# A change to a kernel

A Trainium2 kernel in Tile. Each change is traced through the code before it is run; then its result is given, and at the end why.

## The reference

~~~python
import math
import jax, jax.numpy as jnp
from jax import lax
import numpy as np
D_MODEL = 1024
BATCH = 1
SEQ = 1024
DEPTH = 1
CHUNK = 64
LEFT_CHUNKS = 8
BAND = (LEFT_CHUNKS + 1) * CHUNK
Q_BLOCK = 128
EPS = 1e-6
NEG = -1e30
A_HEADS = 8
A_HEAD_DIM = 64
A_WIDTH = A_HEADS * A_HEAD_DIM
REL_CLIP = 128
B_HEADS = 4
B_HEAD_DIM = 64
B_V_DIM = 2 * B_HEAD_DIM
B_QK_WIDTH = B_HEADS * 2 * B_HEAD_DIM
B_WIDTH = B_HEADS * B_V_DIM
T5_BUCKETS = 32
T5_MAX_DIST = 128
N_BRANCH = 2
D_FF = 2816
MIX_IN = 3 * A_WIDTH + 2 * B_QK_WIDTH + B_WIDTH + N_BRANCH * D_MODEL
SPLITS = list(np.cumsum([A_WIDTH, A_WIDTH, A_WIDTH, B_QK_WIDTH, B_QK_WIDTH, B_WIDTH]).tolist())
kernel_name = "hybrid_chunk_band_diff_attn_gated_macaron"
def rms_norm(x, g):
    xf = x.astype(jnp.float32)
    y = xf * lax.rsqrt(jnp.mean(xf * xf, axis=-1, keepdims=True) + EPS)
    return (y * g.astype(jnp.float32)).astype(x.dtype)
def swiglu_ffn(x, w_in, w_out):
    gate, up = jnp.split(x @ w_in, 2, axis=-1)
    return (jax.nn.silu(gate) * up) @ w_out
def t5_bucket(rel):
    nb = T5_BUCKETS // 2
    ret = jnp.where(rel > 0, nb, 0)
    n = jnp.abs(rel)
    max_exact = nb // 2
    nf = jnp.maximum(n, 1).astype(jnp.float32)
    large = max_exact + (jnp.log(nf / max_exact) / math.log(T5_MAX_DIST / max_exact)
                         * (nb - max_exact)).astype(jnp.int32)
    large = jnp.minimum(large, nb - 1)
    return ret + jnp.where(n < max_exact, n, large)
def chunked_band_attention(q, k, v, rel_table):
    b, s, h, d = q.shape
    nc = s // CHUNK
    qc = q.reshape(b, nc, CHUNK, h, d)
    pad = ((0, 0), (LEFT_CHUNKS * CHUNK, 0), (0, 0), (0, 0))
    kp = jnp.pad(k, pad).reshape(b, nc + LEFT_CHUNKS, CHUNK, h, d)
    vp = jnp.pad(v, pad).reshape(b, nc + LEFT_CHUNKS, CHUNK, h, d)
    kb = jnp.concatenate([kp[:, i:i + nc] for i in range(LEFT_CHUNKS + 1)], axis=2)
    vb = jnp.concatenate([vp[:, i:i + nc] for i in range(LEFT_CHUNKS + 1)], axis=2)
    sc = jnp.einsum('bcqhd,bckhd->bhcqk', qc, kb).astype(jnp.float32) * (d ** -0.5)
    qi = jnp.arange(CHUNK)[:, None]
    kj = jnp.arange(BAND)[None, :]
    rel = kj - LEFT_CHUNKS * CHUNK - qi
    bias = rel_table[:, jnp.clip(rel, -REL_CLIP, REL_CLIP) + REL_CLIP]
    sc = sc + bias[:, None].astype(jnp.float32)
    key_pos = (jnp.arange(nc)[:, None] - LEFT_CHUNKS) * CHUNK + jnp.arange(BAND)[None, :]
    sc = jnp.where((key_pos >= 0)[None, None, :, None, :], sc, NEG)
    p = jax.nn.softmax(sc, axis=-1).astype(v.dtype)
    o = jnp.einsum('bhcqk,bckhd->bcqhd', p, vb)
    return o.reshape(b, s, h * d)
def diff_attention(q, k, v, t5_table, lam, lambda_init, subln_g):
    b, s, h, _, d = q.shape
    nqb = s // Q_BLOCK
    qblocks = q.reshape(b, nqb, Q_BLOCK, h, 2, d).transpose(1, 0, 2, 3, 4, 5)
    key_pos = jnp.arange(s)
    key_chunk = key_pos // CHUNK
    scale = d ** -0.5
    def block(args):
        qblk, bi = args
        q_pos = bi * Q_BLOCK + jnp.arange(Q_BLOCK)
        sc = jnp.einsum('bqhrd,bkhrd->bhrqk', qblk, k).astype(jnp.float32) * scale
        bias = t5_table[:, t5_bucket(key_pos[None, :] - q_pos[:, None])]
        sc = sc + bias[None, :, None].astype(jnp.float32)
        allowed = key_chunk[None, :] <= (q_pos // CHUNK)[:, None]
        sc = jnp.where(allowed, sc, NEG)
        p = jax.nn.softmax(sc, axis=-1)
        attn = p[:, :, 0] - lam * p[:, :, 1]
        return jnp.einsum('bhqk,bkhe->bqhe', attn.astype(v.dtype), v)
    o = lax.map(block, (qblocks, jnp.arange(nqb)))
    o = o.transpose(1, 0, 2, 3, 4).reshape(b, s, h, 2 * d)
    o = rms_norm(o, subln_g) * (1.0 - lambda_init)
    return o.reshape(b, s, h * 2 * d)
def setup_inputs(seed: int = 0) -> dict:
    key = jax.random.key(seed)
    ks = jax.random.split(key, 24)
    def dense(k, shape, fan_in):
        return jax.random.normal(k, shape, jnp.float32) * (fan_in ** -0.5)
    def gain(k, shape):
        return 1.0 + 0.05 * jax.random.normal(k, shape, jnp.float32)
    L = DEPTH
    return {
        "x": jax.random.normal(ks[0], (BATCH, SEQ, D_MODEL), jnp.float32),
        "ffn1_norm": gain(ks[1], (L, D_MODEL)),
        "ffn1_w_in": dense(ks[2], (L, D_MODEL, 2 * D_FF), D_MODEL),
        "ffn1_w_out": dense(ks[3], (L, D_FF, D_MODEL), D_FF),
        "mix_norm": gain(ks[4], (L, D_MODEL)),
        "w_mix_in": dense(ks[5], (L, D_MODEL, MIX_IN), D_MODEL),
        "b_gate": 0.02 * jax.random.normal(ks[6], (L, N_BRANCH * D_MODEL), jnp.float32),
        "rel_bias_a": 0.1 * jax.random.normal(ks[7], (L, A_HEADS, 2 * REL_CLIP + 1), jnp.float32),
        "lambda_q1": 0.1 * jax.random.normal(ks[8], (L, B_HEAD_DIM), jnp.float32),
        "lambda_k1": 0.1 * jax.random.normal(ks[9], (L, B_HEAD_DIM), jnp.float32),
        "lambda_q2": 0.1 * jax.random.normal(ks[10], (L, B_HEAD_DIM), jnp.float32),
        "lambda_k2": 0.1 * jax.random.normal(ks[11], (L, B_HEAD_DIM), jnp.float32),
        "subln_g": gain(ks[12], (L, B_V_DIM)),
        "t5_bias": 0.1 * jax.random.normal(ks[13], (B_HEADS, T5_BUCKETS), jnp.float32),
        "w_branch_a": dense(ks[14], (L, A_WIDTH, D_MODEL), A_WIDTH),
        "w_branch_b": dense(ks[15], (L, B_WIDTH, D_MODEL), B_WIDTH),
        "w_o": dense(ks[16], (L, D_MODEL, D_MODEL), D_MODEL),
        "ffn2_norm": gain(ks[17], (L, D_MODEL)),
        "ffn2_w_in": dense(ks[18], (L, D_MODEL, 2 * D_FF), D_MODEL),
        "ffn2_w_out": dense(ks[19], (L, D_FF, D_MODEL), D_FF),
        "final_norm": gain(ks[20], (D_MODEL,)),
    }
def reference(x, ffn1_norm, ffn1_w_in, ffn1_w_out, mix_norm, w_mix_in, b_gate, rel_bias_a,
              lambda_q1, lambda_k1, lambda_q2, lambda_k2, subln_g, t5_bias,
              w_branch_a, w_branch_b, w_o, ffn2_norm, ffn2_w_in, ffn2_w_out, final_norm):
    b, s, _ = x.shape
    for li in range(DEPTH):
        x = x + 0.5 * swiglu_ffn(rms_norm(x, ffn1_norm[li]), ffn1_w_in[li], ffn1_w_out[li])
        u = rms_norm(x, mix_norm[li])
        proj = u @ w_mix_in[li]
        q_a, k_a, v_a, q_b, k_b, v_b, gate_logits = jnp.split(proj, SPLITS, axis=-1)
        y_a = chunked_band_attention(q_a.reshape(b, s, A_HEADS, A_HEAD_DIM),
                                     k_a.reshape(b, s, A_HEADS, A_HEAD_DIM),
                                     v_a.reshape(b, s, A_HEADS, A_HEAD_DIM),
                                     rel_bias_a[li])
        lambda_init = 0.8 - 0.6 * math.exp(-0.3 * li)
        lam = (jnp.exp(jnp.sum(lambda_q1[li].astype(jnp.float32) * lambda_k1[li].astype(jnp.float32)))
               - jnp.exp(jnp.sum(lambda_q2[li].astype(jnp.float32) * lambda_k2[li].astype(jnp.float32)))
               + lambda_init)
        y_b = diff_attention(q_b.reshape(b, s, B_HEADS, 2, B_HEAD_DIM),
                             k_b.reshape(b, s, B_HEADS, 2, B_HEAD_DIM),
                             v_b.reshape(b, s, B_HEADS, B_V_DIM),
                             t5_bias, lam, lambda_init, subln_g[li])
        g_a, g_b = jnp.split(jax.nn.sigmoid(gate_logits + b_gate[li]), 2, axis=-1)
        merged = g_a * (y_a @ w_branch_a[li]) + g_b * (y_b @ w_branch_b[li])
        x = x + merged @ w_o[li]
        x = x + 0.5 * swiglu_ffn(rms_norm(x, ffn2_norm[li]), ffn2_w_in[li], ffn2_w_out[li])
    return rms_norm(x, final_norm)
_drawn_inputs = setup_inputs
def setup_inputs(seed=0):
    import zlib
    import numpy as np
    out = dict(_drawn_inputs(seed))
    spreads = {}
    factors = {'b_gate': 8.0,
     'rel_bias_a': 8.0,
     'lambda_k1': 8.0,
     'lambda_q2': 8.0,
     'subln_g': 3.158,
     't5_bias': 2.675,
     'ffn2_norm': 3.146}
    for name, (base, spread) in spreads.items():
        noise = np.random.default_rng([zlib.crc32(name.encode()), seed]).standard_normal(out[name].shape)
        drawn = base * np.exp(spread * noise) if base else spread * noise
        out[name] = __import__('jax').numpy.asarray(drawn.astype(out[name].dtype))
    for name, factor in factors.items():
        out[name] = (out[name] * factor).astype(out[name].dtype)
    return out
~~~

## The kernel

This version passes the check below. Parts that the changes do not touch are left out, as marked.

~~~python
import math
from contextlib import ExitStack
import concourse.bass as bass
import concourse.tile as tile
from concourse import mybir
from concourse.masks import make_identity
from concourse._compat import with_exitstack
F32 = mybir.dt.float32
F32R = mybir.dt.float32r
AF = mybir.ActivationFunctionType
ALU = mybir.AluOpType
PSUM = bass.MemoryType.PSUM
DRAM = bass.MemoryType.DRAM
P = 128
S = 1024
D = 1024
NT = S // P
KT = D // P
HALF = 512
FF = 2816
NF = FF // P
NK = NF // 2
A_HEADS, A_DIM = 8, 64
B_HEADS, B_DIM = 4, 64
REL_CLIP = 128
EPS = 1e-6
BIG = 1e30
LAMBDA_INIT = 0.8 - 0.6 * math.exp(0.0)
QA, KA, VA, QB, KB, VB, GATE = 0, 512, 1024, 1536, 2048, 2560, 3072
# ... lines 30 to 32 left out
    (-7, -7, 7), (-6, -6, 6), (-5, -5, 5), (-4, -4, 4), (-3, -3, 3),
    (-2, -2, 2), (-1, -1, 1), (0, 0, 0), (1, 1, 17), (2, 2, 18), (3, 3, 19),
    (4, 4, 20), (5, 5, 21), (6, 6, 22), (7, 7, 23), (8, 11, 24),
    (12, 15, 25), (16, 22, 26), (23, 31, 27), (32, 45, 28), (46, 128, 29),
]
RAW, WU, TF, TT = 10, 10, 10, 3
WA = 640
EA = 768
WB = 1024
HEADS = 5
SKEW = 32
EB = 1152
@with_exitstack
def hybrid_layer_kernel(ctx, tc, x, ffn1_norm, ffn1_w_in, ffn1_w_out, mix_norm, w_mix_in,
                        b_gate, rel_bias_a, lambda_q1, lambda_k1, lambda_q2, lambda_k2,
                        subln_g, t5_bias, w_branch_a, w_branch_b, w_o, ffn2_norm,
                        ffn2_w_in, ffn2_w_out, final_norm, out):
    nc = tc.nc
    x, out = x[0], out[0]
    w_mix = w_mix_in[0]
    const = ctx.enter_context(tc.tile_pool(name="const", bufs=1))
    small = ctx.enter_context(tc.tile_pool(name="small", bufs=4))
    sb = ctx.enter_context(tc.tile_pool(name="sb", bufs=1))
    dram = ctx.enter_context(tc.tile_pool(name="dram", bufs=1, space=DRAM))
    def big(shape, name, dtype=F32R):
        return sb.tile(shape, dtype, tag="big", bufs=14, name=name)
    def raw_tile(shape, name="raw", dtype=F32):
        return sb.tile(shape, dtype, tag="raw", bufs=RAW, name=name)
    def unit(shape, name="unit"):
        return sb.tile(shape, F32R, tag="w", bufs=WU, name=name)
    def temp(shape, name="temp"):
        return sb.tile(shape, F32, tag="f", bufs=TF, name=name)
    def wtemp(shape, name, dtype=F32):
        return sb.tile(shape, dtype, tag="t", bufs=TT, name=name)
    def branch_unit(shape, name):
        return wtemp(shape, name, F32R)
    ident = const.tile([P, P], F32, name="ident")
    make_identity(nc, ident)
    junk = const.tile([P, D], mybir.dt.bfloat16, name="junk")
    neg_half = const.tile([P, 1], F32, name="neg_half")
    nc.vector.memset(neg_half, -0.5)
    def split(src, hi, lo, scale=None, on_pool=False):
        if scale is None:
            nc.scalar.copy(out=hi, in_=src)
        else:
            nc.scalar.activation(out=hi, in_=src, func=AF.Copy, scale=scale)
        h = hi.bitcast(F32)
        if scale is None:
            (nc.gpsimd if on_pool else nc.vector).tensor_tensor(out=lo, in0=src, in1=h, op=ALU.subtract)
        else:
            nc.vector.scalar_tensor_tensor(out=lo, in0=src, scalar=scale, in1=h,
                                           op0=ALU.mult, op1=ALU.subtract)
    def split_units(src, make=unit, on_pool=False):
        hi, lo = (make(list(src.shape), n) for n in ("whi", "wlo"))
        split(src, hi, lo, on_pool=on_pool)
        return hi, lo
    def add(out_, a, b, op=ALU.add):
        nc.vector.tensor_tensor(out=out_, in0=a, in1=b, op=op)
    def w_cols(w, c0, n, k0=0, nk=KT):
        return w.rearrange("(k p) f -> p k f", p=P)[:, k0:k0 + nk, c0:c0 + n]
    def load(src, tile_):
        nc.sync.dma_start(out=tile_, in_=src)
        return tile_
    def move(eng, dst, src):
        eng.dma_start(out=dst.bitcast(F32), in_=src.bitcast(F32))
    def mm3(ps, a, b, first, last, shared=False):
        nc.tensor.matmul(ps, a[0], b[0], start=first, stop=False, skip_group_check=shared)
        nc.tensor.matmul(ps, a[0], b[1], start=False, stop=False, skip_group_check=shared)
        nc.tensor.matmul(ps, a[1], b[0], start=False, stop=last, skip_group_check=shared)
    def load_gain(g, eng=nc.gpsimd):
        t = sb.tile([P, D], F32, tag="gain", bufs=1, name="gain")
        eng.dma_start(out=t, in_=g.partition_broadcast(P))
        return t
    def rsqrt(v, tag="r", bufs=4):
        r = small.tile([P, 1], F32, tag=tag, bufs=bufs, name="r")
        nc.gpsimd.tensor_tensor(out=r, in0=v, in1=neg_half, op=ALU.pow)
        return r
    def halves(xt):
        return [xt[:, :HALF], xt[:, HALF:]]
    def store_rows(dst, xt):
        for d in range(2):
            nc.sync.dma_start(out=dst[:, d * HALF:(d + 1) * HALF], in_=xt[d])
    PRODUCTS = (("A11", "B11", "q"), ("S1", "T1", "r"), ("A12", "B21", "s"), ("S2", "T2", "q"),
                ("S4", "B22", "r"), ("S3", "T3", "q"), ("A22", "N4", "q"))
    U_OPS = ("A11", "A12", "S1", "S2", "S3", "S4", "A22")
    def new_u(names):
        return {n: tuple(big([P, 4, HALF], f"{n}{c}") for c in "hl") for n in names}
    class Row:
        def __init__(self, x):
            self.x, self.ssq = x, small.tile([P, 2], F32, tag="rsq", bufs=10, name="rsq")
        def take(self, d=None):
            c = slice(0, D) if d is None else slice(d * HALF, (d + 1) * HALF)
            nc.scalar.activation(out=junk[:, :c.stop - c.start], in_=self.x[:, c], func=AF.Square, scale=D ** -0.5,
                                 accum_out=self.ssq[:, d or 0:(d or 0) + 1])
        def scale(self, gain):
            v = small.tile([P, 1], F32, tag="v", name="v")
            nc.vector.tensor_scalar(out=v, in0=self.ssq[:, 0:1], scalar1=EPS, scalar2=None, op0=ALU.add)
            nc.vector.scalar_tensor_tensor(out=self.x, in0=self.x, scalar=rsqrt(v), in1=gain,
                                           op0=ALU.mult, op1=ALU.mult)
        def take_right(self, gain):
            self.take(1)
            r = self.x[:, HALF:]
            add(r, r, gain[:, HALF:], ALU.mult)
        def scale_halves(self, gain):
            v = small.tile([P, 1], F32, tag="v", name="v")
            nc.vector.scalar_tensor_tensor(out=v, in0=self.ssq[:, 0:1], scalar=EPS, in1=self.ssq[:, 1:2],
                                           op0=ALU.add, op1=ALU.add)
            r = rsqrt(v)
            left, right = halves(self.x)
            nc.scalar.activation(out=right, in_=right, func=AF.Copy, scale=r)
            nc.vector.scalar_tensor_tensor(out=left, in0=left, scalar=r, in1=gain[:, :HALF],
                                           op0=ALU.mult, op1=ALU.mult)
    def put(u, name, t, rows, ps):
        tr = ps.tile([P, 4, P], F32, tag="tr", bufs=2, name="tr")
        for k in range(4):
            nc.tensor.transpose(tr[:, k, :], rows[:, k * P:(k + 1) * P], ident)
        split(tr, *(v[:, :, t * P:(t + 1) * P] for v in u[name]))
    def norm0(t, row0, u, ps):
        for d, name in enumerate(("A11", "A12")):
            put(u, name, t, halves(row0.x)[d], ps)
    def norm1a(t, row0, row1, u, ps):
        (a11, a12), (a21, a22) = halves(row0.x), halves(row1.x)
        s1 = temp([P, HALF], "s1")
        add(s1, a21, a22)
        add(a21, a11, a21, ALU.subtract)
        put(u, "S1", t, s1, ps)
        add(a11, s1, a11, ALU.subtract)
        add(a12, a12, a11, ALU.subtract)
        put(u, "S2", t, a11, ps)
        put(u, "S4", t, a12, ps)
    def norm1b(t, row1, u, ps):
        put(u, "S3", t, halves(row1.x)[0], ps)
        put(u, "A22", t, halves(row1.x)[1], ps)
    def weight_ops(blocks, shape):
        t = {}
        def diff(name, a, b):
            t[name] = wtemp(shape, name)
            add(t[name], a, b, ALU.subtract)
            return t[name]
        def get(name):
            if name == "T1":
                diff("T1", blocks["B12"], blocks["B11"])
            elif name == "T2":
                diff("T2", blocks["B22"], t["T1"])
            elif name == "T3":
                diff("T3", blocks["B22"], blocks["B12"])
            elif name == "N4":
                diff("N4", blocks["B21"], t["T2"])
            return split_units(t[name] if name in t else blocks[name])
        return get
    class Combine:
        def __init__(self, ps, shape, sink):
            self.ps, self.shape, self.sink, self.held, self.chains = ps, shape, sink, {}, {}
            self.spill = False
        def acc(self, m):
            name = "p" if self.spill and m == 0 else PRODUCTS[m][2]
            first = name not in self.chains
            if first:
                n = math.prod(self.shape[1:])
                full = self.ps.tile([P, HALF], F32, tag="mm", bufs=6, name="prod")[:, :n]
                self.chains[name] = (full if len(self.shape) == 2 else
                                     full.rearrange("p (a b) -> p a b", a=self.shape[1]))
            return self.chains[name], first
        def after(self, m, p):
            def hold(name):
                self.held[name] = temp(self.shape, name)
                nc.scalar.copy(out=self.held[name], in_=p)
            def give(name, th, blk):
                h = self.held[name]
                add(h, p, h)
                self.sink(th, blk, h)
# ... lines 204 to 222 left out
    def flush():
        while later:
            later.pop()()
    class Pair:
        def __init__(self, w, c1, c2, u, ps, sink, spill=False):
            self.w, self.c, self.u = w, (c1, c2), u
            self.sums = Combine(ps, [P, HALF], sink)
            self.todo = list(range(len(PRODUCTS)))
            self.spill = spill
            self.sums.spill = spill
        def product(self, m, get):
            an, bn, _ = PRODUCTS[m]
            w = get(bn)
            acc, first = self.sums.acc(m)
            for k in range(4):
                mm3(acc, [v[:, k, :] for v in w], [v[:, k, :] for v in self.u[an]],
                    first and k == 0, k == 3, not first)
            self.sums.after(m, acc)
        def load(self, n):
            return load(w_cols(self.w, self.c[n], P), raw_tile([P, KT, P]))
        def head(self):
            r1 = self.load(0)
            get = weight_ops({"B11": r1[:, :4], "B21": r1[:, 4:]}, [P, 4, P])
            for m in (0, 2):
                self.product(m, get)
                self.todo.remove(m)
        def rest(self):
            r1, r2 = (self.load(n) for n in range(2))
            get = weight_ops({"B11": r1[:, :4], "B21": r1[:, 4:], "B12": r2[:, :4], "B22": r2[:, 4:]},
                             [P, 4, P])
            for n, m in enumerate(self.todo[:-1]):
                self.product(m, get)
                if n == 0:
                    flush()
            later.append(lambda: self.product(self.todo[-1], get))
    def run_all(gen):
        for _ in gen:
            pass
    def ffn_in(w_in, u, ps, extra=None):
        silu, hid = [], {}
        def put(name, i, src):
            nc.sync.dma_start(out=h_ops[name][i], in_=src)
# ... lines 265 to 310 left out
    OUT = {"P1": ("A11", "B11", "q", 0, 0), "P2": ("A12", "B21", "s", 0, 0), "P3": ("S4", "B22", "r", 0, 1),
           "P4": ("A22", "N4", "q", 1, 0), "P5": ("S1", "T1", "r", 1, 1), "P6": ("S2", "T2", "q", 0, 1),
           "P7": ("S3", "T3", "q", 1, 1)}
    FFN_ORDER = ("P1", "P5", "P6", "P3", "P7", "P2", "P4")
    WO_ORDER = ("P1", "P2", "P6", "P5", "P3", "P7", "P4")
    FFN_LOADS = {(0, 0): (("B11", 0, 8),), (0, 1): (("B11", 8, 11), ("B12", 0, 4)),
# ... lines 317 to 319 left out
    WO_LOADS = {(0, 0): (("B11", 0, 4), ("B21", 0, 4), ("B12", 0, 4), ("B22", 0, 4))}
    def out_projection(w_out, operand, order, loads, scale, x_src, x_dst, ps,
# ... lines 322 to 327 left out
        def load_block(name, i0, i1):
            n = 2 if name == "B11" else 4
            for j0 in range(i0, i1, n):
                r = min(n, i1 - j0)
                b = raw_tile([P, 2, HALF], name) if n == 2 else big([P, 4, HALF], name, F32)
                nc.sync.dma_start(out=b[:, :r], in_=wv[int(name[1]) - 1][
                    :, j0:j0 + r, (int(name[2]) - 1) * HALF:int(name[2]) * HALF])
                for i in range(r):
                    blocks[name, j0 + i] = b[:, i, :]
# ... lines 337 to 349 left out
        def prepare(th, dh):
            for t in range(4):
                if th:
                    whole[t] = whole[t] or raw_tile([P, D], "xc")
                    rows[1][t] = halves(whole[t])
                elif t % 2 == 0 and rows[0][t][1 - dh] is None:
                    xu = big([P, 2, 2, HALF], "x", F32)
                    for n in range(4):
                        rows[0][t + n // 2][n % 2] = xu[:, n // 2, n % 2, :]
                load(x_src[4 * th + t][:, dh * HALF:(dh + 1) * HALF], rows[th][t][dh])
        for m, name in enumerate(order):
# ... lines 361 to 363 left out
            if first:
                banks[chain] = [ps.tile([P, HALF], F32, tag=tag, bufs=n, name="po") for tag, n in
# ... lines 366 to 393 left out
            if done:
                complete.add((th, dh))
                if th:
                    (mid if dh else late)(whole)
                elif (0, 1 - dh) in complete and not last:
                    early()
    def drams(n, shape, name, dtype=F32):
        return [dram.tile(shape, dtype, name=f"{name}{i}") for i in range(n)]
    def stored(name, i, c=slice(0, HALF)):
        if name != "A11":
            return load(h_ops[name][i][:, c], temp([P, c.stop - c.start], "ha"))
        if i % 4 == 0:
            stored.tile = big([P, 4, HALF], "ha", F32)
        return load(h_ops[name][i], stored.tile[:, i % 4, :])
    def renorm(x_dst, gain, u, ps, projection, extra_heads=0):
        row0, row1 = [], []
        def early():
            u.update(new_u(("A11", "A12")))
            for t in range(4):
                row0.append(Row(load(x_dst[t], raw_tile([P, D], "xt"))))
            for t in range(4):
                row0[t].take()
                row0[t].scale(gain)
                norm0(t, row0[t], u, ps)
        def mid(rows):
            for t in range(4):
                row1.append(Row(rows[t]))
                nc.sync.dma_start(out=x_dst[4 + t][:, HALF:], in_=rows[t][:, HALF:])
                row1[t].take_right(gain)
        def late(rows):
            u.update(new_u(("S1", "S2", "S4")))
            for t in range(4):
                nc.sync.dma_start(out=x_dst[4 + t][:, :HALF], in_=rows[t][:, :HALF])
                row1[t].take(0)
                row1[t].scale_halves(gain)
                for _ in range(1 + extra_heads * (t == 0)):
                    next(projection, None)
                norm1a(t, row0[t], row1[t], u, ps)
            next(projection, None)
            u.update(new_u(("S3", "A22")))
            for t in range(4):
                norm1b(t, row1[t], u, ps)
        return early, mid, late
    h_ops = {n: drams(NK, [P, HALF], f"h{n}") for n in U_OPS}
    x_part = drams(NT, [P, D], "xp")
    x_mid = drams(NT, [P, D], "xm")
    x_mix = drams(NT, [P, D], "xx")
    q_d = drams(8, [2, P, S], "q", F32R)
    k_d = drams(8, [2, P, S], "k", F32R)
    v_d = drams(2, [S, 2 * HALF], "v", F32R)
    g_d = drams(2 * KT, [P, S], "g")
    ta_d = drams(KT, [P, S], "ta")
    diag_a = dram.tile([A_HEADS, SKEW, EA], F32, name="diag_a")
    diag_b = dram.tile([B_HEADS, SKEW, EB], F32, name="diag_b")
    rows = lambda a: [a[t * P:(t + 1) * P, :] for t in range(NT)]
    gsub = const.tile([P, 1], F32, name="gsub")
    bg = const.tile([P, 16], F32, name="bg")
    neg_lam = const.tile([P, 1], F32, name="neg_lam")
    lams = []
    def setup(ps):
        def stage(shape, name):
            return sb.tile(shape, F32, tag="gain", bufs=1, name=name)
        def negate(dst, src):
            nc.gpsimd.tensor_scalar(out=dst, in0=src, scalar1=-1.0, scalar2=None, op0=ALU.mult)
        for q, k in ((lambda_q1, lambda_k1), (lambda_q2, lambda_k2)):
            qk = []
            for v in (q, k):
                vt = small.tile([P, B_DIM], F32, tag="lv", bufs=2, name="lv")
                nc.gpsimd.dma_start(out=vt, in_=v[0].partition_broadcast(P))
                qk.append(vt)
            dot = small.tile([P, 1], F32, tag="dot", name="dot")
            nc.vector.tensor_tensor_reduce(out=qk[0], in0=qk[0], in1=qk[1], scale=1.0, scalar=0.0,
                                           op0=ALU.mult, op1=ALU.add, accum_out=dot)
            lams.append(dot)
        nc.gpsimd.dma_start(out=gsub, in_=subln_g[0].rearrange("(p o) -> p o", o=1))
        nc.gpsimd.tensor_scalar(out=gsub, in0=gsub, scalar1=1.0 - LAMBDA_INIT, scalar2=None, op0=ALU.mult)
        bg_rows = stage([16, P], "bg_rows")
        nc.gpsimd.dma_start(out=bg_rows, in_=b_gate[0].rearrange("(j p) -> j p", p=P))
        trb = ps.tile([P, 4, P], F32, tag="tr", bufs=2, name="trb")
        nc.tensor.transpose(trb[:, 0, :16], bg_rows, ident[:16, :16])
        nc.vector.tensor_copy(out=bg, in_=trb[:, 0, :16])
        def spread(src, heads, n):
            return bass.AP(src.tensor, src.offset, [[n, heads], [0, P // heads], [1, n]])
        def write_rows(diag, heads, length, src, e0, e1):
            r = P // heads
            for c in range(SKEW // r):
                nc.gpsimd.dma_start(out=diag[:, c * r:(c + 1) * r, e0:e1], in_=src)
        yield
        ea = stage([P, EA], "ea")
        n_clip = EA - (2 * REL_CLIP + 1)
        nc.gpsimd.dma_start(out=ea[:, n_clip:], in_=spread(rel_bias_a[0], A_HEADS, 2 * REL_CLIP + 1))
        negate(ea[:, n_clip:], ea[:, n_clip:])
        nc.gpsimd.tensor_copy(out=ea[:, :n_clip], in_=ea[:, n_clip:n_clip + 1].to_broadcast([P, n_clip]))
        write_rows(diag_a, A_HEADS, EA, ea, 0, EA)
        yield
        tb = small.tile([P, 32], F32, tag="tb", bufs=1, name="tb")
        nc.gpsimd.dma_start(out=tb, in_=spread(t5_bias, B_HEADS, 32))
        for e0, e1 in ((0, EB - HALF), (EB - HALF, EB)):
            eb = stage([P, EB - HALF], "eb")
            for lo, hi, b in T5_RUNS:
                i0, i1 = max(lo + 1023, e0), min(hi + 1024, e1)
                if i0 < i1:
                    negate(eb[:, i0 - e0:i1 - e0], tb[:, b:b + 1].to_broadcast([P, i1 - i0]))
            write_rows(diag_b, B_HEADS, EB, eb[:, :e1 - e0], e0, e1)
            yield
    with tc.tile_pool(name="ps1", bufs=1, space=PSUM) as ps:
# ... lines 500 to 519 left out
        def project_v(br, c0):
# ... lines 521 to 524 left out
            def make_sink(a):
                def sink(th, blk, ap):
                    for s in range(2):
                        o = sb.tile([P, HALF], F32R, tag="f", bufs=TF, name="vo")
# ... lines 529 to 540 left out
            for ms in ((0, 1), (2, 3), (4, 5), (6,)):
                ops = {}
                for a in range(2):
                    for m in ms:
# ... lines 545 to 548 left out
                        for s in range(2):
                            c = slice((2 * a + s) * P, (2 * a + s + 1) * P)
                            for k in range(4):
                                mm3(acc[:, s, :], [v[:, k, c] for v in u2[an]],
                                    [v[:, k % 2, :] for v in ops[m][k // 2]],
                                    first and s == 0 and k == 0, k == 3, not (first and s == 0))
                        ch[a].after(m, acc)
        def qk_sink(n):
            def sink(th, blk, ap):
                hi = sb.tile([P, HALF], F32R, tag="f", bufs=TF, name="qkh")
                own = (th, blk) != (1, 0)
                lo = ap if own else temp([P, HALF], "qkl")
                split(ap, hi, lo, scale=-0.125 if blk == 0 else None)
                lo = lo.bitcast(F32R)
                for c, v in enumerate((hi, lo)):
                    move(nc.sync, (k_d if blk else q_d)[n][c, :, th * HALF:(th + 1) * HALF], v)
            return sink
        def gate_sink(j):
            def sink(th, blk, ap):
                dst = ap if (th, blk) != (1, 0) else temp([P, HALF], "sig")
                nc.scalar.activation(out=dst, in_=ap, func=AF.Sigmoid, bias=bg[:, KT * blk + j:KT * blk + j + 1])
                nc.sync.dma_start(out=g_d[KT * blk + j][:, th * HALF:(th + 1) * HALF], in_=dst)
            return sink
        def mixer_in():
            pairs = []
            for n in range(8):
                q0, k0 = (QA, KA) if n < 4 else (QB, KB)
                pairs.append(Pair(w_mix, q0 + (n % 4) * P, k0 + (n % 4) * P, u2, ps, qk_sink(n)))
            pairs += [Pair(w_mix, GATE + j * P, GATE + D + j * P, u2, ps, gate_sink(j), j < 2) for j in range(KT)]
            for p in pairs[8:15]:
                p.head()
                yield
            for n, p in enumerate(pairs[10:15] + pairs[8:10] + pairs[:8] + pairs[15:]):
                p.rest()
                if n in (10, 11):
                    flush()
                    project_v(n - 10, (VA, VB)[n - 10])
        gain = load_gain(mix_norm[0])
        mix = mixer_in()
        out_projection(ffn1_w_out[0], stored, FFN_ORDER, FFN_LOADS, 0.5, rows(x), x_mid, ps,
                       *renorm(x_mid, gain, u2, ps, mix, 2))
        run_all(mix)
        flush()
    ys = []
    with tc.tile_pool(name="ps2", bufs=1, space=PSUM) as ps:
        e1, e2 = (small.tile([P, 1], F32, tag="le", bufs=2, name="le") for _ in range(2))
        nc.scalar.activation(out=e1, in_=lams[0], func=AF.Exp)
        nc.scalar.activation(out=e2, in_=lams[1], func=AF.Exp)
        nc.vector.tensor_tensor(out=e2, in0=e2, in1=e1, op=ALU.subtract)
        nc.vector.tensor_scalar(out=neg_lam, in0=e2, scalar1=-LAMBDA_INIT, scalar2=None, op0=ALU.add)
        def load_qkv(n):
            qs, ks, kl = (big([P, 2, S], name) for name in ("qs", "ks", "kl"))
            for c in range(2):
                half = slice(64 * c, 64 * c + 64)
                move(nc.sync, qs[half], q_d[n][c].rearrange("(h p) s -> p h s", p=64))
                for v, kt in enumerate((ks, kl)):
                    move(nc.sync, kt[half], k_d[n][v].rearrange("(h p) s -> p h s", p=64))
            vt = big([P, NT, 256], "vt")
            move(nc.sync, vt, v_d[n // 4].rearrange("(t p) c -> p t c", p=P)[:, :, (n % 4) * 256:(n % 4 + 1) * 256])
            return qs, ks, kl, vt
        def scores(qkv, h, i, k0, w):
            qs, ks, kl, _ = qkv
            n = 1 if w <= HALF else 2
            wc = w // n
            sc = ps.tile([P, 2, HALF], F32, tag="sc", bufs=2, name="sc")
            c = slice(i * P, (i + 1) * P)
            for m in range(n):
                kc = slice(k0 + m * wc, k0 + (m + 1) * wc)
                nc.tensor.matmul(sc[:, m, :wc], qs[:, h, c], ks[:, h, kc], start=True, stop=False)
                nc.tensor.matmul(sc[:, m, :wc], qs[:, h, c], kl[:, h, kc], start=False, stop=True)
            return sc[:, :n, :wc], n
        def softmax(sc, n, nb, dst, rs):
            mn = small.tile([P, 1], F32, tag="mn", name="mn")
            d3 = dst.rearrange("p (n w) -> p n w", n=n)
            nc.vector.tensor_tensor_reduce(out=d3, in0=sc, in1=nb.rearrange("p (n w) -> p n w", n=n),
                                           scale=1.0, scalar=3e38, op0=ALU.add, op1=ALU.min, accum_out=mn)
            nc.scalar.activation(out=dst, in_=dst, func=AF.Exp, bias=mn, scale=-1.0, accum_out=rs)
        def transpose_p(blocks):
            pt = ps.tile([P, 4, P], F32, tag="pt", bufs=2, name="pt")
            for b, p in enumerate(blocks):
                nc.tensor.transpose(pt[:, b, :], p, ident)
            return split_units(pt[:, :len(blocks), :].rearrange("p b q -> p (b q)"))
        def bias_rows(dst, diag, h, length, w):
            nc.gpsimd.memset(dst[:64, w - 64:], BIG)
            if diag is diag_a:
                nc.gpsimd.memset(dst[64:, :64], BIG)
            for p in range(0, P, SKEW):
                c0, c1 = (0, w - 64) if p < 64 else (64 if diag is diag_a else 0, w)
                nc.sync.dma_start(out=dst[p:p + SKEW, c0:c1],
                                  in_=bass.AP(diag.tensor, diag.offset + h * SKEW * length + P - 1 - p + c0,
                                              [[length - 1, SKEW], [1, c1 - c0]]))
        def run(jobs, filler=None):
            live = []
            for step, job in enumerate(list(jobs) + [None] * 4):
                for g in [job] + live[::-1] if job else live[::-1]:
                    next(g, None)
                live = (live + [job] if job else live)[-4:]
        def jobs_a(pr):
            ctx_ = {}
            def job(sb_, h):
                if not ctx_:
                    ctx_["qkv"] = load_qkv(pr)
                    ctx_["y"] = big([P, 2, S], "y")
                    ys.append(ctx_["y"])
                    ctx_["nb"] = big([P, 2, S], "nb", F32)
                    for hh in range(2):
                        bias_rows(ctx_["nb"][:, hh, :WA], diag_a, 2 * pr + hh, EA, WA)
                qkv, y, nb = (ctx_[n] for n in ("qkv", "y", "nb"))
                vt = qkv[3]
                i0, i1 = 2 * sb_, 2 * sb_ + 1
                first = [max(0, i - 4) for i in (i0, i1)]
                slots = [(kb, s) for kb in range(first[1], i0 + 1) for s in range(2)]
                if first[0] < first[1]:
                    slots.append((first[0], 0))
                slots.append((i1, 1))
                pms = []
                for s, i in enumerate((i0, i1)):
                    w = (i - first[s] + 1) * P
                    sc, n = scores(qkv, h, i, first[s] * P, w)
                    pm = raw_tile([P, D], "pm")[:, :w]
                    rs = small.tile([P, 1], F32, tag="rs", name="rs")
                    softmax(sc, n, nb[:, h, WA - w:WA], pm, rs)
                    ri = small.tile([P, 1], F32, tag="ri", name="ri")
                    nc.vector.reciprocal(out=ri, in_=rs)
                    nc.gpsimd.tensor_tensor(out=pm, in0=pm, in1=ri.to_broadcast([P, w]), op=ALU.mult)
                    pms.append(pm)
                yield
                yield
                pts = []
                for u0 in range(0, len(slots), 4):
                    pts.append(transpose_p([pms[s][:, (kb - first[s]) * P:(kb - first[s] + 1) * P]
                                            for kb, s in slots[u0:u0 + 4]]))
                yield
                pv = ps.tile([P, 256], F32, tag="pv", bufs=2, name="pv")
                b = 0
                while b < len(slots):
                    kb, s = slots[b]
                    nq = 2 if b + 1 < len(slots) and slots[b + 1][0] == kb else 1
                    o = (b % 4) * P
                    for c in range(2):
                        nc.tensor.matmul(pv[:, s * P:(s + nq) * P], vt[:, kb, 128 * h:128 * h + 128],
                                         pts[b // 4][c][:, o:o + nq * P], start=(b == 0 and c == 0),
                                         stop=(b + nq == len(slots) and c == 1))
                    b += nq
                if h == 0:
                    ctx_["ysum"] = temp([P, 256], "ysum")
                ysum = ctx_["ysum"]
                rh, rl = slice(64 * h, 64 * h + 64), slice(64 - 64 * h, 128 - 64 * h)
                nc.scalar.copy(out=ysum[rh, :], in_=pv[rl, :])
                nc.vector.tensor_tensor(out=ysum[rh, :], in0=pv[rh, :], in1=ysum[rh, :], op=ALU.add)
                if h == 1:
                    c = slice(sb_ * 256, (sb_ + 1) * 256)
                    split(ysum, y[:, 0, c], y[:, 1, c], on_pool=True)
            return [job(sb_, h) for sb_ in range(4) for h in range(2)]
        def branch_a():
            for jj in range(KT // 2):
                wr = load(w_cols(w_branch_a[0], jj * 256, 256, 0, 4), sb.tile([P, 4, 256], F32, tag="gain", bufs=1, name="wa"))
                for j in (2 * jj, 2 * jj + 1):
                    w = split_units(wr[:, :, (j % 2) * P:(j % 2 + 1) * P], branch_unit)
                    for n in range(2):
                        c = slice(n * HALF, (n + 1) * HALF)
                        gl = load(g_d[j][:, c], temp([P, HALF], "gl"))
                        pb = ps.tile([P, HALF], F32, tag="pv", bufs=2, name="pb")
                        for k in range(4):
                            mm3(pb, [v[:, k, :] for v in w], [ys[k][:, v, c] for v in range(2)], k == 0, k == 3)
                        nc.vector.tensor_tensor(out=gl, in0=pb, in1=gl, op=ALU.mult)
                        nc.sync.dma_start(out=ta_d[j][:, c], in_=gl)
                        yield
        def jobs_b(hb, filler):
            ctx_ = {}
            def job(i):
                if not ctx_:
                    ctx_["qkv"] = load_qkv(4 + hb)
                    ctx_["y"] = big([P, 2, S], "y")
                    ys.append(ctx_["y"])
                    if hb % 2 == 0:
                        nbs.append(big([P, 2, S], "nb", F32))
                        for hh in range(2):
                            bias_rows(nbs[-1][:, hh, :], diag_b, hb + hh, EB, WB)
                    ctx_["nb"] = nbs[-1][:, hb % 2, :]
                qkv, y, nb = (ctx_[n] for n in ("qkv", "y", "nb"))
                vt = qkv[3]
                w = (i + 1) * P
                pr, rs = [], []
                for r in range(2):
                    sc, n = scores(qkv, r, i, 0, w)
                    pm = raw_tile([P, WB], "pm")[:, :w]
                    s_ = small.tile([P, 1], F32, tag="rs", name="rs")
                    softmax(sc, n, nb[:, WB - w:], pm, s_)
                    pr.append(pm)
                    rs.append(s_)
                r1, r2 = (small.tile([P, 1], F32, tag="ri", name="ri") for _ in range(2))
                nc.vector.reciprocal(out=r1, in_=rs[0])
                nc.vector.reciprocal(out=r2, in_=rs[1])
                nc.vector.scalar_tensor_tensor(out=r2, in0=r2, scalar=neg_lam, in1=rs[0],
                                               op0=ALU.mult, op1=ALU.mult)
                nc.vector.scalar_tensor_tensor(out=pr[0], in0=pr[1], scalar=r2, in1=pr[0],
                                               op0=ALU.mult, op1=ALU.add)
                yield
                yield
                pts = []
                for b0 in range(0, i + 1, 4):
                    pts.append(transpose_p([pr[0][:, b * P:(b + 1) * P] for b in range(b0, min(b0 + 4, i + 1))]))
                due[0] += 0.5
                while due[0] >= 1:
                    due[0] -= 1
                    next(filler, None)
                yield
                pv = ps.tile([P, 256], F32, tag="pv", bufs=2, name="pv")
                for kb in range(i + 1):
                    c = slice((kb % 4) * P, (kb % 4 + 1) * P)
                    pt = pts[kb // 4]
                    nc.tensor.matmul(pv, pt[0][:, c], vt[:, kb, :], start=kb == 0, stop=False)
                    nc.tensor.matmul(pv[:, 0:P], pt[1][:, c], vt[:, kb, 0:P], start=False, stop=kb == i)
                o1 = temp([P, P], "o1")
                nc.scalar.activation(out=o1, in_=pv[:, P:], func=AF.Copy, scale=r1)
                o2 = temp([P, P], "o2")
                nc.scalar.activation(out=o2, in_=pv[:, :P], func=AF.Copy, scale=r1)
                nc.gpsimd.tensor_tensor(out=o1, in0=o1, in1=o2, op=ALU.add)
                sq = temp([P, P], "sq")
                v = small.tile([P, 1], F32, tag="v", name="v")
                nc.vector.tensor_tensor_reduce(out=sq, in0=o1, in1=o1, scale=1.0 / P, scalar=EPS,
                                               op0=ALU.mult, op1=ALU.add, accum_out=v)
                dg = small.tile([P, P], F32, tag="dg", bufs=2, name="dg")
                nc.gpsimd.tensor_tensor(out=dg, in0=ident, in1=rsqrt(v).to_broadcast([P, P]), op=ALU.mult)
                yield
                tr = ps.tile([P, 4, P], F32, tag="pt", bufs=2, name="try")
                nc.tensor.matmul(tr[:, 0, :], o1, dg, start=True, stop=True)
                c = slice(i * P, (i + 1) * P)
                split(tr[:, 0, :], y[:, 0, c], y[:, 1, c], scale=gsub)
            return [job(i) for i in range(NT)]
        jobs, nbs = [], []
        for pr in range(4):
            jobs += jobs_a(pr)
        filler = branch_a()
        due = [0]
        for hb in range(4):
            jobs += jobs_b(hb, filler)
        run(jobs)
        for _ in filler:
            pass
    with tc.tile_pool(name="ps3", bufs=1, space=PSUM) as ps:
        mo = {n: big([P, 4, HALF], f"m{n}", F32) for n in U_OPS}
        for jj in range(KT // 2):
            wr = load(w_cols(w_branch_b[0], jj * 256, 256, 0, 4), raw_tile([P, 4, 256]))
            for odd in range(2):
                j = 2 * jj + odd
                w = split_units(wr[:, :, odd * P:(odd + 1) * P], branch_unit)
                for th in range(2):
                    c = slice(th * HALF, (th + 1) * HALF)
                    gl = load(g_d[KT + j][:, c], temp([P, HALF], "gl"))
                    ta = load(ta_d[j][:, c], temp([P, HALF], "tA"))
                    pb = ps.tile([P, HALF], F32, tag="mm", bufs=6, name="pb")
                    for k in range(4):
                        mm3(pb, [v[:, k, :] for v in w], [ys[4 + k][:, v, c] for v in range(2)], k == 0, k == 3)
                    nc.vector.tensor_tensor(out=gl, in0=pb, in1=gl, op=ALU.mult)
                    if (odd, th) == (0, 1):
                        a21 = ta
                    else:
                        m = mo["A12" if odd and not th else "A22" if odd else "A11"][:, jj, :]
                    add(a21 if (odd, th) == (0, 1) else m, gl, ta)
            a11, a12, a22, s1, s2, s3, s4 = (mo[n][:, jj, :] for n in ("A11", "A12", "A22", "S1", "S2", "S3", "S4"))
            add(s1, a21, a22)
# ... lines 812 to 816 left out
        ffn2 = ffn_in(ffn2_w_in[0], u3, ps)
        out_projection(w_o[0], lambda n, i, c=slice(0, HALF): mo[n][:, i, c], WO_ORDER, WO_LOADS, 1.0, x_mid, x_mix, ps,
                       *renorm(x_mix, gain, u3, ps, ffn2))
        run_all(ffn2)
        gain_f = load_gain(final_norm)
        def finish2(t, row):
            nc.sync.dma_start(out=out[t * P:(t + 1) * P, :], in_=row.x)
        row1 = []
        def early2():
            for t in range(4):
                row = Row(load(x_part[t], raw_tile([P, D], "xt")))
                row.take()
                row.scale(gain_f)
                finish2(t, row)
        def mid2(rows):
            for t in range(4):
                row1.append(Row(rows[t]))
                row1[t].take_right(gain_f)
        def late2(rows):
            for t in range(4):
                row1[t].take(0)
                row1[t].scale_halves(gain_f)
                finish2(4 + t, row1[t])
        out_projection(ffn2_w_out[0], stored, FFN_ORDER, FFN_LOADS, 0.5, x_mix, x_part, ps,
                       early2, mid2, late2, True)
_INS = ['x', 'ffn1_norm', 'ffn1_w_in', 'ffn1_w_out', 'mix_norm', 'w_mix_in', 'b_gate', 'rel_bias_a',
        'lambda_q1', 'lambda_k1', 'lambda_q2', 'lambda_k2', 'subln_g', 't5_bias', 'w_branch_a',
        'w_branch_b', 'w_o', 'ffn2_norm', 'ffn2_w_in', 'ffn2_w_out', 'final_norm']
_OUTS = [((1, S, D), 'float32')]
def kernel(**inputs):
# ... lines 847 to 853 left out
    for name in _INS:
        a = _np.ascontiguousarray(inputs[name])
        arrays[f"in_{name}_dram"] = a
        args.append(nc.dram_tensor(f"in_{name}_dram", a.shape, _mybir.dt.from_np(a.dtype), kind="ExternalInput").ap())
    for i, (shape, dtype) in enumerate(_OUTS):
        dt = _mybir.dt.from_np(_np.dtype(dtype))
        args.append(nc.dram_tensor(f"out_{i}_dram", shape, dt, kind="ExternalOutput").ap())
# ... lines 861 to 866 left out
~~~

## The check

Each version is built for the chip and then run in the instruction-level simulator with its race detector on. The run must end, and the outputs must be finite and agree with the reference within bounds. A version can fail by a data race, a semaphore race, a deadlock, NaN or inf, wrong values, a read of memory that it has not written, or a refusal by the build. The simulator fills memory that was never written with NaN and refuses most reads of bytes that still belong to an earlier tile. Tile gives a tile its slot at its first write; tiles of one tag take their slots in the order in which the code first writes them, while other ready work may be reordered; a deadlock over slots is found when the kernel is built.

## Change 1, to the kernel above

~~~diff
--- before.py
+++ after.py
@@ -39,6 +39,7 @@
 WA = 640
 EA = 768
 WB = 1024
+MIX = [0] + [min(16, (n * 8 + 6) // 13 if n <= 13 else 8 + (8 * (n - 13)) // 19) for n in range(1, 33)]
 HEADS = 5
 SKEW = 32
 EB = 1152
@@ -443,6 +444,7 @@
     v_d = drams(2, [S, 2 * HALF], "v", F32R)
     g_d = drams(2 * KT, [P, S], "g")
     ta_d = drams(KT, [P, S], "ta")
+    y_d = drams(7, [P, 2, S], "y", F32R)
     diag_a = dram.tile([A_HEADS, SKEW, EA], F32, name="diag_a")
     diag_b = dram.tile([B_HEADS, SKEW, EB], F32, name="diag_b")
     rows = lambda a: [a[t * P:(t + 1) * P, :] for t in range(NT)]
@@ -589,7 +591,7 @@
                        *renorm(x_mid, gain, u2, ps, mix, 2))
         run_all(mix)
         flush()
-    ys = []
+    ys, last_y = [], []
     with tc.tile_pool(name="ps2", bufs=1, space=PSUM) as ps:
         e1, e2 = (small.tile([P, 1], F32, tag="le", bufs=2, name="le") for _ in range(2))
         nc.scalar.activation(out=e1, in_=lams[0], func=AF.Exp)
@@ -637,23 +639,24 @@
                 nc.sync.dma_start(out=dst[p:p + SKEW, c0:c1],
                                   in_=bass.AP(diag.tensor, diag.offset + h * SKEW * length + P - 1 - p + c0,
                                               [[length - 1, SKEW], [1, c1 - c0]]))
-        def run(jobs, filler=None):
+        def run(jobs):
             live = []
-            for step, job in enumerate(list(jobs) + [None] * 4):
+            for job in list(jobs) + [None] * 4:
+                if callable(job):
+                    job()
+                    continue
                 for g in [job] + live[::-1] if job else live[::-1]:
                     next(g, None)
                 live = (live + [job] if job else live)[-4:]
         def jobs_a(pr):
             ctx_ = {}
+            def begin():
+                ctx_["nb"] = big([P, 2, S], "nb", F32)
+                for hh in range(2):
+                    bias_rows(ctx_["nb"][:, hh, :WA], diag_a, 2 * pr + hh, EA, WA)
+                ctx_["qkv"] = load_qkv(pr)
             def job(sb_, h):
-                if not ctx_:
-                    ctx_["qkv"] = load_qkv(pr)
-                    ctx_["y"] = big([P, 2, S], "y")
-                    ys.append(ctx_["y"])
-                    ctx_["nb"] = big([P, 2, S], "nb", F32)
-                    for hh in range(2):
-                        bias_rows(ctx_["nb"][:, hh, :WA], diag_a, 2 * pr + hh, EA, WA)
-                qkv, y, nb = (ctx_[n] for n in ("qkv", "y", "nb"))
+                qkv, nb = (ctx_[n] for n in ("qkv", "nb"))
                 vt = qkv[3]
                 i0, i1 = 2 * sb_, 2 * sb_ + 1
                 first = [max(0, i - 4) for i in (i0, i1)]
@@ -697,9 +700,13 @@
                 nc.scalar.copy(out=ysum[rh, :], in_=pv[rl, :])
                 nc.vector.tensor_tensor(out=ysum[rh, :], in0=pv[rh, :], in1=ysum[rh, :], op=ALU.add)
                 if h == 1:
-                    c = slice(sb_ * 256, (sb_ + 1) * 256)
-                    split(ysum, y[:, 0, c], y[:, 1, c], on_pool=True)
-            return [job(sb_, h) for sb_ in range(4) for h in range(2)]
+                    y = sb.tile([P, 2, 256], F32R, tag="f", bufs=TF, name="ya")
+                    split(ysum, y[:, 0, :], y[:, 1, :], on_pool=True)
+                    move(nc.sync, y_d[pr][:, :, sb_ * 256:(sb_ + 1) * 256], y)
+            return begin, [job(sb_, h) for sb_ in range(4) for h in range(2)]
+        def load_y(n):
+            ys.append(big([P, 2, S], "y"))
+            move(nc.sync, ys[-1], y_d[n])
         def branch_a():
             for jj in range(KT // 2):
                 wr = load(w_cols(w_branch_a[0], jj * 256, 256, 0, 4), sb.tile([P, 4, 256], F32, tag="gain", bufs=1, name="wa"))
@@ -716,17 +723,15 @@
                         yield
         def jobs_b(hb, filler):
             ctx_ = {}
+            def begin():
+                if hb % 2 == 0:
+                    nbs.append(big([P, 2, S], "nb", F32))
+                    for hh in range(2):
+                        bias_rows(nbs[-1][:, hh, :], diag_b, hb + hh, EB, WB)
+                ctx_["nb"] = nbs[-1][:, hb % 2, :]
+                ctx_["qkv"] = load_qkv(4 + hb)
             def job(i):
-                if not ctx_:
-                    ctx_["qkv"] = load_qkv(4 + hb)
-                    ctx_["y"] = big([P, 2, S], "y")
-                    ys.append(ctx_["y"])
-                    if hb % 2 == 0:
-                        nbs.append(big([P, 2, S], "nb", F32))
-                        for hh in range(2):
-                            bias_rows(nbs[-1][:, hh, :], diag_b, hb + hh, EB, WB)
-                    ctx_["nb"] = nbs[-1][:, hb % 2, :]
-                qkv, y, nb = (ctx_[n] for n in ("qkv", "y", "nb"))
+                qkv, nb = (ctx_[n] for n in ("qkv", "nb"))
                 vt = qkv[3]
                 w = (i + 1) * P
                 pr, rs = [], []
@@ -749,9 +754,7 @@
                 pts = []
                 for b0 in range(0, i + 1, 4):
                     pts.append(transpose_p([pr[0][:, b * P:(b + 1) * P] for b in range(b0, min(b0 + 4, i + 1))]))
-                due[0] += 0.5
-                while due[0] >= 1:
-                    due[0] -= 1
+                if hb > 1:
                     next(filler, None)
                 yield
                 pv = ps.tile([P, 256], F32, tag="pv", bufs=2, name="pv")
@@ -775,16 +778,32 @@
                 tr = ps.tile([P, 4, P], F32, tag="pt", bufs=2, name="try")
                 nc.tensor.matmul(tr[:, 0, :], o1, dg, start=True, stop=True)
                 c = slice(i * P, (i + 1) * P)
-                split(tr[:, 0, :], y[:, 0, c], y[:, 1, c], scale=gsub)
-            return [job(i) for i in range(NT)]
-        jobs, nbs = [], []
+                if hb == 3:
+                    if i == 0:
+                        last_y.append(big([P, 2, S], "y"))
+                    y = last_y[0][:, :, c]
+                else:
+                    y = sb.tile([P, 2, P], F32R, tag="f", bufs=TF, name="yb")
+                split(tr[:, 0, :], y[:, 0, :], y[:, 1, :], scale=gsub)
+                if hb < 3:
+                    move(nc.sync, y_d[4 + hb][:, :, c], y)
+            return begin, [job(i) for i in range(NT)]
+        nbs = []
+        filler = branch_a()
+        a, b = [jobs_a(pr) for pr in range(4)], [jobs_b(hb, filler) for hb in range(4)]
+        loads = {(0, 0): (a[0], b[0]), (0, 4): (a[1],), (1, 0): (b[1],), (1, 4): (a[2],), (2, 4): (a[3],), (3, 2): (b[2],)}
+        jobs, mixed = [], b[0][1] + b[1][1]
         for pr in range(4):
-            jobs += jobs_a(pr)
-        filler = branch_a()
-        due = [0]
-        for hb in range(4):
-            jobs += jobs_b(hb, filler)
+            for n, job in enumerate(a[pr][1]):
+                jobs += [l[0] for l in loads.get((pr, n), ())] + [job]
+                done = 8 * pr + n + 1
+                want = MIX[done]
+                while 16 - len(mixed) < want:
+                    jobs.append(mixed.pop(0))
+        jobs += [lambda n=n: load_y(n) for n in range(4)] + b[2][1][:2] + [b[3][0]] + b[2][1][2:]
+        jobs += b[3][1][:4] + [lambda n=n: load_y(n) for n in range(4, 7)] + b[3][1][4:]
         run(jobs)
+        ys.extend(last_y)
         for _ in filler:
             pass
     with tc.tile_pool(name="ps3", bufs=1, space=PSUM) as ps:
~~~

### Trace

1. The diff, hunk by hunk.
   - `MIX` is a schedule table of 33 entries.
   - `y_d` is seven DRAM tiles of [128, 2, 1024].
   - `last_y` is a new list.
   - `run` now calls callables at once, without a pipeline step.
   - `jobs_a` gets `begin` (nb and qkv, 5 tiles of tag "big"). The y result goes to an "f" tile and then by DMA to `y_d[pr]`.
   - `load_y` reads `y_d[n]` into a "big" tile.
   - `jobs_b` gets `begin` (5 or 4 "big" tiles). The filler is stepped only for `hb > 1`, and y goes to `y_d[4 + hb]`, or to `last_y` for `hb == 3`.
   - The new job list interleaves a and b, with `begin` and `load_y` calls placed in it.

2. Table values. For n = 1..13, `(8n+6)//13` gives 1,1,2,2,3,4,4,5,6,6,7,7,8. For n = 14..32 the values are 8,8,9,9,10,10,10,11,11,12,12,13,13,13,14,14,15,15,16. The eight b0 jobs are therefore out after `done` = 13. b1[0] follows a1[7] (done 16), b1[6] follows a3[5] (done 30), and exactly one job, b1[7], follows a3[7] (done 32).

3. Are the "f" tiles legal and large enough? "ya" is [P, 2, 256] at 4 bytes, 2 KiB per partition, equal to a [P, HALF] tile. "yb" is 1 KiB. `split` writes `hi` on ScalarE, and `lo` on GpSimd with both inputs in SBUF (`ysum` and `hi`). For b the second op is on VectorE with one PSUM input, `tr`, and `h` in SBUF. No GpSimd operand is in PSUM, and the DMA moves only SBUF and DRAM. This closes.

4. Can the 14 "big" slots deadlock? First writes are numbered in order: a0 1-5, b0 6-10, a1 11-15, b1 16-19, a2 20-24, a3 25-29, b2 30-34, `load_y` 35-38, b3 39-42, `load_y` 43-45, `last_y` 46.
   - a1's vt (15) needs one release. The a0 nb is last read by a0[7]'s first segment, before a1[0].
   - b1 (16-19) needs five releases, all from a0.
   - a2's kl (23) needs nine: a0 gives five and b0's qkv four. b0[7] stands after a1[4], and its pv segment comes three steps later, at a1[7]'s step. a2[0] is two steps after that. Tile 24 adds one a1 release, which exists once a1[7] has its scores.
   - a3 (29) needs 15: 14 from a0, b0 and a1, plus one from a2.
   - b2 (34) needs 20: 19 from a0, b0, a1 and a2, plus one from a3 or b1.
   - 38 and 42 need 24 and 28. When a3 and b1 end, 29 have been released, the first b nb included.
   - 46 needs 32, and b2's four qkv tiles make 33.
   
   No cycle is found: each release comes from work that does not need the waiting tile.

5. Does the filler find its operands? `branch_a` reads `ys[k]` for k = 0..3. It is first stepped in b2[0]'s third segment, after the four `load_y` calls have appended. b2 and b3 give 16 steps, matching 4 × 2 × 2 yields. `ys` then holds 0-3, 4-6, and `last_y` by `ys.extend(last_y)`, so `ys[4 + k]` in the third pool is ordered correctly. This closes as far as the names go; the contents remain.

6. Are `y_d[4]` to `y_d[6]` written before their reads? A b job has five segments. The write `move(nc.sync, y_d[4 + hb][:, :, c], y)` is in the fifth, four steps after the first. The last b2 job is followed by b3[0..3] and then `load_y(4..6)`. At b3[3]'s step b2[7] is still among the four in `live`, so its fifth segment is traced before the callable runs. These reads are fully covered. b0 and b1 are earlier: b1[7] is followed by all eight b2 jobs and more. This closes.

7. Are `y_d[0]` to `y_d[3]` written before their reads? An a job has four segments: scores, an empty one, the transposes, and pv with the split and `move(nc.sync, y_d[pr][:, :, sb_ * 256:(sb_ + 1) * 256], y)`. The write is traced three steps after the first segment. `y_d[0..2]` are long complete. For `y_d[3]` the tail of the list is a3[5], b1[6], a3[6], a3[7], b1[7], then `load_y(0..3)`.
   - a3[5] (sb_ = 2) starts at step t and is in its fourth segment at t+3, which is a3[7]'s step. Columns 512:768 are written.
   - a3[7] (sb_ = 3, h = 1) runs its first segment at t+3 and its second, empty one at t+4, b1[7]'s step.
   - `run` then meets the lambdas: `if callable(job): job(); continue`. They advance no generator, so `load_y(3)` is traced here.
   - a3[7]'s third segment comes with b2[0], and its fourth, holding the only write of `y_d[3][:, :, 768:1024]`, with b2[1].

8. Could Tile put the read after that write? It derives dependencies from the traced order of accesses. A read traced first has no earlier write of columns 768:1024 to depend on, and the later write is ordered behind the read as a write-after-read. `y_d` has no other writer and is fresh in this kernel. The DMA in `load_y(3)`, `move(nc.sync, ys[-1], y_d[n])`, takes all 1024 columns, so a quarter of both the hi and lo parts comes from DRAM never written. The fault holds on every schedule.

9. Where do those bytes go? `ys[3][:, v, c]` for n = 1 covers columns 512:1024 and is the moving operand of `mm3(pb, ...)` at k = 3. The bad columns reach `ta_d[j]`, then `merged` and the output. Nothing overwrites `ys[3]` in between. Since unwritten memory is NaN in the simulator, NaN would follow wherever the read itself is not refused.

10. Remaining places. `begin` issues `bias_rows` before `load_qkv`, with both sources written in the earlier phase. `last_y` is created in b3[0]'s fifth segment, at b3[4]'s step, before any other b3 fifth segment. The third-pool `mo` needs seven slots beside the second four `ys`, and the first four are freed by the drained filler.

11. Weighing. Slots, engines and the b-side reloads close. The one certain fault is that `load_y(3)` is traced two steps before a3[7] writes the last 256 columns of `y_d[3]`. The forecast is a read of never-written memory; NaN in the output is the same fault seen later.

Verdict before the run: it reads memory that it has not written, or goes out of bounds (chance of passing: 4 in 100).

### Result

The version produced NaN or inf.

~~~text
NonfiniteError: y3_220 has 65536 nan elements, 25%
~~~

## Trying a fix

Step 7 found this fault. The message's y3 is `y_d[3]`: columns 768:1024 give 128 × 2 × 256 = 65536 elements, 25%. In this job list `load_y(3)` must follow b2[1]'s step, where the last write is traced, and all four `load_y` calls must precede b2[2]'s step, where the filler first reads `ys`.

~~~diff
--- before.py
+++ after.py
@@ -801,5 +801,5 @@
                 while 16 - len(mixed) < want:
                     jobs.append(mixed.pop(0))
-        jobs += [lambda n=n: load_y(n) for n in range(4)] + b[2][1][:2] + [b[3][0]] + b[2][1][2:]
+        jobs += b[2][1][:2] + [lambda n=n: load_y(n) for n in range(4)] + [b[3][0]] + b[2][1][2:]
         jobs += b[3][1][:4] + [lambda n=n: load_y(n) for n in range(4, 7)] + b[3][1][4:]
         run(jobs)
~~~

a3[7] runs its fourth segment in b2[1]'s step, so the reload now depends on the write of columns 768:1024. The first-write order of the "big" tiles stays b2 30-34, `load_y` 35-38, b3 39-42, so the release counts 24 and 28 still hold. The filler still finds four entries in `ys`. The later reload already follows b2[7]'s fifth segment. What remains is a value fault that the NaN hid, or a slot fault from the new order. Chance of passing: 91 in 100.

The patched version passed the check.

The run confirms that the new place of the four reloads removes the NaN; the patched version was not run on a chip. The patch cures the fault, since the read now follows the write in the trace. It gives up tracing the reloads ahead of b2[0] and b2[1], for `load_y(0)` to `load_y(2)` too. By the same count, moving `load_y(3)` alone between b2[1] and b2[2] would have served; that was not run.

## Why change 1 failed

The rule comes from `run`: an a job's write needs three further job steps, and callables count for none; Tile follows the traced order. Before the change `y` stayed on chip, and `due` held the filler back until b0[3]'s step, one after a3[7]'s fourth segment.

A chip would be harmed too (not run): the traced order makes the DMA read whatever the DRAM held before, and `branch_a` multiplies it into `ta_d`.

The trace in hindsight. The fault forecast was the real one. The message reports it as NaN in `y_d[3]` itself, not in the output. Step 7 decided it, by running the five jobs that stand before the `load_y(0..3)` entries and seeing that the lambdas advance no generator.

Steps 7 and 8 decide the case and hold; they rest on no left-out lines. Step 10's word that the sources of `load_qkv` are written earlier does so in part, since the stores to `v_d` are not printed; the same goes for `bias_rows`, since the lines that step `setup`, which writes `diag_a` and `diag_b`, are not printed either. Step 4's question about slots is settled for the failing version by its having been built and run, and for the patched version by its pass. The trace named no second fault, and the patched version showed none.

To carry over. When a tile kept on chip becomes a DRAM round trip inside generator-pipelined jobs, count the steps between the last producer job and the reload, and check whether the reload entry advances the pipeline.
